# A change to a kernel

A Trainium2 kernel in raw Bass. Each change is traced through the code before it is run; then its result is given, and at the end why.

## The inputs

From the reference program:

~~~python
D_MODEL = 2048
BATCH = 1
SEQ = 256
DEPTH = 1
DEC_BATCH = 8
DEC_SEQ = 4
PAST_LEN = 256
PAGE_SIZE = 128
HEAD_DIM = 128
N_HEADS = D_MODEL // HEAD_DIM
H_A = N_HEADS // 2
H_M = N_HEADS - H_A
W_A = H_A * HEAD_DIM
W_M = H_M * HEAD_DIM
MIX_WIDTH = W_A + W_M
QK_M = 2 * W_M
N_IN = 3 * W_A + H_A + QK_M + 2 * W_M + 2 * H_M
D_FF = 128 * ((8 * D_MODEL // 3 + 127) // 128)
CONV_W = 4
MLSTM_CHUNK = 64
Q_BLOCK = 128
EPS = 1e-6
ATTN_SCALE = HEAD_DIM ** -0.5
kernel_name = 'fox_mlstm_parallel_heads_macaron_step'
~~~

The reference program's inputs, by name, type and shape:

~~~text
x_prompt: float32 [1, 256, 2048]
x_sample: float32 [8, 4, 2048]
cache_k: float32 [1, 20, 128, 8, 128]
cache_v: float32 [1, 20, 128, 8, 128]
cache_logf: float32 [1, 20, 128, 8]
state_conv: float32 [1, 8, 3, 2048]
state_C: float32 [1, 8, 8, 128, 128]
state_n: float32 [1, 8, 8, 128]
state_m: float32 [1, 8, 8]
page_table: int32 [8, 2]
g_ffn1: float32 [1, 2048]
w1_gate: float32 [1, 2048, 5504]
w1_up: float32 [1, 2048, 5504]
w1_down: float32 [1, 5504, 2048]
g_mix: float32 [1, 2048]
w_in: float32 [1, 2048, 7192]
b_fox_f: float32 [1, 8]
b_m_i: float32 [1, 8]
b_m_f: float32 [1, 8]
conv_w: float32 [1, 4, 2048]
conv_b: float32 [1, 2048]
g_q: float32 [1, 128]
g_k: float32 [1, 128]
g_out_a: float32 [1, 8, 128]
g_out_m: float32 [1, 8, 128]
w_out: float32 [1, 2048, 2048]
g_ffn2: float32 [1, 2048]
w2_gate: float32 [1, 2048, 5504]
w2_up: float32 [1, 2048, 5504]
w2_down: float32 [1, 5504, 2048]
~~~

## The kernel

This version passes the check below. Parts that the changes do not touch are left out, as marked.

~~~python
from contextlib import ExitStack
import concourse.bass as bass
from concourse import mybir
from concourse.alu_op_type import AluOpType as ALU
F32 = mybir.dt.float32
F32R = mybir.dt.float32r
I32 = mybir.dt.int32
ACT = mybir.ActivationFunctionType
AX = mybir.AxisListType
P = 128
D = 2048
KD = D // P
TP = 256
NB = 8
TS = 4
SM = NB * TS
T = TP + SM
H = 8
HD = 128
# ... lines 20 to 24 left out
SCALE = float(HD) ** -0.5
# ... lines 26 to 34 left out
NBANK = 8
# ... lines 36 to 38 left out
TT = [(0, P), (1, P), (2, SM)]
# ... lines 40 to 42 left out
        self.turn, self.index, self.real, self.tiles = turn, index, real, tiles
        self.turns = nk // SLOTS
        self.width = P * len(tiles)
def plan():
    turn, index, out = 0, 0, {}
# ... lines 48 to 56 left out
    for n, part in ((0, swiglu), (0, mixer), (1, ending)):
# ... lines 58 to 62 left out
def build(nc, A, O):
# ... lines 64 to 66 left out
    def sem(name):
        if name not in sems:
            sems[name] = ctx.enter_context(nc.semaphore(name))
        return sems[name]
# ... lines 71 to 81 left out
    ident, ones = t_("ident", [P, P]), t_("ones", [P, P])
# ... lines 83 to 88 left out
    seq_half, seq_rows, head_rows, strip = t_("seq_half", [P, 2]), t_("seq_rows", [P, SM]), t_("head_rows", [P, H]), t_("strip", [P, 4])
# ... lines 90 to 92 left out
    sel = t_("sel", [P, H, P], F32R)
    one_hot = t_("one_hot", [P, H, SM])
    vecs = t_("vecs", [P, 146])
    gq_scaled = t_("gq_scaled", [P, 1])
    w_gates_flat = t_("w_gates", [P, KD * 3 * H + H])
    w_gates = w_gates_flat[:, 0:KD * 3 * H].rearrange("p (k c) -> p k c", c=3 * H)
# ... lines 99 to 102 left out
    X = t_("X", [P, KD, T])
# ... lines 104 to 115 left out
    ps = ctx.enter_context(nc.psum_tensor("ps", [P, NBANK, 512], F32))
    V_FFN, V_MIX, V_CB, V_CW, V_GQ, V_GK, V_GA, V_GM = (0, 32), 16, 48, 64, 128, 129, 130, 138
# ... lines 118 to 137 left out
    kmn = r_("kmn", [P, 2, H * HD])
    qn = r_("qn", [P, H, SM])
    C1 = r_("C1", [P, NB, HD])
    qw = (r_("qw0", [P, H, SM]), qw1)
# ... lines 142 to 144 left out
    C_ring = [C0[:, :, :], C1[:, :, :]] + [w_raw[:, i, :].rearrange("p (b e) -> p b e", b=NB) for i in (2, 3)]
# ... lines 146 to 162 left out
    with scope_mixer:
# ... lines 164 to 166 left out
        with scope:
            qa, ka = l_("qa", [P, H, T]), l_("ka", [P, H, T])
# ... lines 169 to 171 left out
            neg_c_parts = l_("neg_hi", [P, TP], F32R), neg_c_r
# ... lines 173 to 198 left out
        with scope:
# ... lines 200 to 204 left out
            vmn = l_("vmn", [P, 3, H, HD + 1])
# ... lines 206 to 229 left out
    with scope:
        y_rows = l_("y_rows", [P, 3, D])
# ... lines 232 to 234 left out
    bank_done, banks_free = sem("bank_done"), sem("banks_free")
    small_loaded, pool_const = sem("small_loaded"), sem("pool_const")
    out_stored = sem("out_stored")
# ... lines 238 to 243 left out
    def wait_bank(eng, g, turn, gi, b):
        n = len(g.tiles)
        if b < n - 1:
            eng.wait_ge(bank_done, gi * (NBANK - 1) + (b + 1 if b < n - 2 else NBANK - 1))
# ... lines 248 to 259 left out
    def x_final(eng, i, t):
        if i == 0:
            eng.wait_ge(sem("xT_copied"), t + 1)
        else:
            g = groups["down0b" if i == 1 else "out_m"]
            eng.wait_ge(banks_free, NBANK + g.index * NBANK + t + 1)
    def y_part(t, q0, q1):
        n, c = TT[t][1], slice(q0 * 4 * P, q1 * 4 * P)
        out = O["y_prompt"][0, t * P:(t + 1) * P, c] if t < 2 else O["y_sample"].rearrange("b t d -> (b t) d")[:, c]
        return out, y_rows[0:n, t, c]
# ... lines 270 to 274 left out
    def _(sp):
# ... lines 276 to 319 left out
        def load_rows(part):
            c = X_COLS[part]
            for t in range(2):
                if part > 0 or t == 1:
                    sp.dma_start(x_rows[:, t, c], A["x_prompt"][0, t * P:(t + 1) * P, c]).then_inc(sem(f"x_loaded{part}"), 16)
            if part > 0:
                sp.dma_start(x_rows[0:SM, 2, c], A["x_sample"].rearrange("b t d -> (b t) d")[:, c]).then_inc(
                    sem(f"x_loaded{part}"), 16)
# ... lines 328 to 347 left out
        def load_state(h):
            sp.dma_start(C_ring[h % 4], A["state_C"][0, :, h, :, :].rearrange("b d e -> d b e")).then_inc(
                sem(f"C_loaded{h % 4}"), 16)
# ... lines 351 to 370 left out
        def values(p):
            pid = sp.value_load(pages_sb[0:1, p:p + 1], min_val=0, max_val=A["cache_v"].shape[1] - 1)
            sp.dma_start(v_page[p], A["cache_v"][0][bass.ds(pid, 1), :, :, :].rearrange("a s h d -> (a s) (h d)")
                         ).then_inc(v_loaded(p)[0], 16)
        def load_first_pages():
# ... lines 376 to 378 left out
            sp.wait_ge(banks_free, NBANK + G_A * NBANK)
            for p in range(3):
                keys(p)
        def load_pages():
# ... lines 383 to 385 left out
            for s in range(SLOTS):
                sp.wait_ge(w_hi_ready, groups["in_m"].turn * SLOTS + (s + 1))
                sp.wait_ge(w_lo_ready, groups["in_m"].turn * SLOTS + (s + 1))
# ... lines 389 to 398 stand in the diff
            sp.wait_ge(sem("new_keys"), 1)
            for p in range(10, NB * NPG):
                if p == 14:
                    sp.wait_ge(sem("o_done"), H)
                values(p)
        def state_traffic():
            def free_state(h):
                sp.wait_ge(sem(f"C_stored{h % 4}"), 16 * (h // 4 + 1))
            sp.wait_ge(banks_free, NBANK + G_O * NBANK)
# ... lines 408 to 412 left out
            for h in range(H):
                sp.wait_ge(sem("C_new"), h + 1)
                sp.dma_start(O["C_sample"][0, :, h, :, :].rearrange("b d e -> d b e"), C_ring[h % 4]).then_inc(
# ... lines 416 to 422 left out
            free_state(7)
        load_mixer("in_a", 4, wi, 0, before_last=load_first_pages)
        load_mixer("in_m", 3, wi, COL_M, load_pages)
# ... lines 426 to 434 stand in the diff
        nc.gpsimd.memset(ones[:, :], 1.0).then_inc(pool_const, 1)
        nc.gpsimd.memset(ident[:, :], 0.0).then_inc(pool_const, 1)
        nc.gpsimd.memset(w_gates_flat[:, KD * 3 * H:KD * 3 * H + H], 0.0)
        pool.wait_ge(pool_const, 2)
# ... lines 439 to 442 left out
        nc.gpsimd.affine_select(out=block4[:, :].rearrange("p (b t) -> p b t", t=TS),
                                in_=ones[0:SM, 0:SM].rearrange("p (b t) -> p b t", t=TS), compare_op=ALU.is_ge,
                                fill=0.0, base=0, pattern=[[-TS, NB], [0, TS]], channel_multiplier=1)
        nc.gpsimd.affine_select(out=ident[:, :], in_=ident[:, :], compare_op=ALU.not_equal, fill=1.0, base=0,
                                pattern=[[-1, P]], channel_multiplier=1).then_inc(pool_const, 1)
        pool.wait_ge(pool_const, 3)
        nc.gpsimd.affine_select(out=block4[:, :].rearrange("p (b t) -> p b t", t=TS),
                                in_=block4[:, :].rearrange("p (b t) -> p b t", t=TS), compare_op=ALU.is_ge,
                                fill=0.0, base=TS - 1, pattern=[[TS, NB], [0, TS]],
                                channel_multiplier=-1).then_inc(pool_const, 1)
        nc.gpsimd.affine_select(out=strip[:, :], in_=ones[:, 0:4], compare_op=ALU.is_ge, fill=0.0, base=0,
                                pattern=[[-SM, 4]], channel_multiplier=1).then_inc(pool_const, 1)
        pool.wait_ge(pool_const, 5)
        nc.gpsimd.affine_select(out=strip[:, :], in_=strip[:, :], compare_op=ALU.is_ge, fill=0.0, base=SM - 1,
                                pattern=[[SM, 4]], channel_multiplier=-1).then_inc(pool_const, 1)
# ... lines 458 to 475 left out
        def store(dst, src):
            pool.dma_start(dst, src).then_inc(out_stored, 16)
# ... lines 478 to 493 left out
        pool.wait_ge(banks_free, NBANK + G_A * NBANK)
# ... lines 495 to 513 left out
        for j in range(H, 2 * H):
            pool.wait_ge(sem("conv_used"), 2 * (j + 1))
            nc.gpsimd.tensor_scalar(ext[:, j, 0:T], ext[:, j, 0:T], SCALE, None, ALU.mult).then_inc(sem("km_ready"), 1)
# ... lines 517 to 521 left out
        for i in range(2):
            half = slice(16 * i, 16 * (i + 1))
# ... lines 524 to 537 left out
        pool.wait_ge(banks_free, NBANK + OUT_M.index * NBANK)
# ... lines 539 to 545 left out
        store(O["m_sample"][0].rearrange("b h -> h b"),
              m_row[:, TP:T].rearrange("h (b t) -> h b t", t=TS)[:, :, TS - 1])
        for t in range(3):
            pool.wait_ge(sem("y_rows_ready"), (1, 3, 2)[t])
            pool.wait_ge(sem("y_rows_ready_v"), (2, 1, 3)[t])
            store(*y_part(t, 0, 2))
        for t in range(3):
# ... lines 553 to 559 stand in the diff
            pool.wait_ge(sem(f"Cp_stored{b}"), 16 * (H // 2))
    TILE0 = {f"gu{n}{part}": 43 * n + f for n in (0, 1) for part, f in (("c", 0), ("a", 3), ("b", CHUNK))}
    HID0 = {"c": 0, "a": 3, "b": 0}
    NGRP = {"c": 1, "a": 5, "b": 5}
    EARLY = KD // 2
    @block.scalar
    def _(act):
        def split_hi(turn, slot, width):
# ... lines 568 to 570 left out
            nc.scalar.copy(w_hi[:, slot, 0:width], w_raw[:, slot, 0:width]).then_inc(w_hi_ready, 1)
# ... lines 572 to 589 left out
        def ya_operand_hi(h):
            act.wait_ge(sem("ya_scaled"), 1 + h + 1)
            nc.scalar.copy(ya_hi[:, h, :], ya[:, h, :]).then_inc(sem("xn_hi"), 1)
        def ym_operand_hi(h):
            act.wait_ge(sem("ym_scaled"), h + 1)
            nc.scalar.copy(ym_hi[:, h, :], vm[:, h, :]).then_inc(sem("xn_hi"), 1)
# ... lines 596 to 599 left out
        def x_hi(i, t):
# ... lines 601 to 607 left out
            nc.scalar.activation(X_OP[i][0][:, t, :], src, ACT.Copy,
                                 scale=vecs[:, gain:gain + 1]).then_inc(sem("xn_hi"), 1)
        def x_square_pair(m):
# ... lines 611 to 613 left out
            nc.scalar.activation(x_pairs[m][:, :, :], X[:, 2 * m:2 * m + 2, :], ACT.Square).then_inc(sem("x_squared"), 2)
        def x_square(i, t):
            x_final(act, i, t)
            if t >= 3:
                act.wait_ge(sem("x_added"), (KD - 1) * i + t - 2)
            elif i >= 1:
                act.wait_ge(sem("x_added"), (KD - 1) * i)
            nc.scalar.activation(x_acc if t == 0 else x_sq[t % 2], X[:, t, :], ACT.Square).then_inc(sem("x_squared"), 1)
# ... lines 622 to 690 left out
        act.wait_ge(pool_const, 1)
# ... lines 692 to 705 left out
        def natural_copy(dst, bank, i, made, name):
            t, half, n = i // 2, i % 2, TT[i // 2][1]
            act.wait_ge(sem(made), i + 1)
            nc.scalar.copy(dst[0:n, t, half * 512:half * 512 + 512], ps[0:n, bank, :]).then_inc(sem(name), 1)
        for i in range(1, 4):
            turn0 = g.turn + i * g.turns
            for kt in range(g.turns):
# ... lines 713 to 727 left out
                if i == 3 and kt == 0:
                    for j in range(4):
                        act.wait_ge(banks_free, NBANK + (g.index + 2) * NBANK + j + 1)
# ... lines 731 to 752 left out
        def pt_copy(h):
# ... lines 754 to 756 left out
            nc.scalar.copy(PT[:, h % 2, :], ps[:, 2 + h % 2, 0:384]).then_inc(sem("pt_ready"), 1)
# ... lines 758 to 775 left out
        nc.scalar.copy(PTs[:, :], ps[:, 0, :]).then_inc(sem("sample_pT_ready"), 1)
        nc.scalar.copy(PTn[:, :], ps[0:SM, 2, 256:512]).then_inc(sem("sample_pT_ready"), 1)
# ... lines 778 to 784 left out
        nc.scalar.activation(em_row[:, :], m_row[:, :], ACT.Exp, scale=-1.0).then_inc(sem("rows_exp"), 1)
# ... lines 786 to 806 left out
        def sigmoid(i):
            act.wait_ge(banks_free, NBANK + (IN_O.index + i + 1) * NBANK)
# ... lines 809 to 811 left out
        for step in range(16):
# ... lines 813 to 829 left out
            if step == 15:
                act.wait_ge(w_used, O_MOST)
                for i in range(2):
                    act.wait_ge(sem("kmsT_done"), i + 1)
                    nc.scalar.copy(kms[:, i * 512:(i + 1) * 512], ps[:, 7 - 2 * i, :]).then_inc(sem("kms_ready"), 1)
# ... lines 835 to 861 left out
        for step in range(4, 20):
# ... lines 863 to 883 left out
        act.wait_ge(out_stored, 18 * 16)
        swiglu(1)
        def y_copy(u):
# ... lines 887 to 892 stand in the diff
            if kt == g.turns + 2:
                y_copy(6)
            if kt == g.turns + 3:
                y_copy(8)
# ... lines 897 to 904 stand in the diff
        chain = [0]
        def link(ins):
            chain[0] += 1
            ins.then_inc(sem("dve_chain"), 1)
            dve.wait_ge(sem("dve_chain"), chain[0])
# ... lines 910 to 969 left out
        def out_add(g, i, tile):
            n = len(g.tiles)
            for b in range(n):
                wait_bank(dve, g, g.turn + i * g.turns, g.index + i, b)
                x = X[:, tile + b, :]
                nc.vector.tensor_tensor(x, ps[:, b, 0:T], x, ALU.add).then_inc(banks_free, 1 if b < n - 1 else NBANK + 1 - n)
# ... lines 976 to 986 left out
        def x_copy(t):
            dve.wait_ge(sem("xT_done"), t + 1)
            nc.vector.tensor_copy(X[:, t, :], ps[:, 1 + t if t < 4 else 6 + t % 2, 0:T]).then_inc(sem("xT_copied"), 1)
        def x_add(i, t):
            dve.wait_ge(sem("x_squared"), KD * i + t + 1)
            if t >= 2:
                dve.wait_ge(sem("x_added"), (KD - 1) * i + t - 1)
# ... lines 994 to 1000 left out
        def first_group(i, g):
# ... lines 1002 to 1016 left out
            for kt in range(1, g.turns):
# ... lines 1018 to 1036 left out
                    for t in range(4 * kt + 4, 4 * kt + 8):
                        x_lo(i, t)
                if i >= 1 and kt < 3:
                    for t in range(EARLY + 4 * kt - 4, EARLY + 4 * kt):
# ... lines 1041 to 1057 stand in the diff
                for pair in range(2):
                    split_pair(turn0 + kt, 2 * pair, g.width)
                    j, n = 2 * kt - 2 + pair, 2 * g.turns - 2
                    for t in range(j * EARLY // n, (j + 1) * EARLY // n):
# ... lines 1062 to 1064 left out
            residual(g, 1, scale)
            split_pair(turn0 + g.turns, 2, after)
        def first_half(g, scale):
            split_turns(g, g.turn, g.turns, UW)
            residual(g, 0, scale)
            split_pair(g.turn + g.turns, 2, UW)
        def swiglu(n):
            hid_hi, hid_lo = mem[n]["hid"]
            gate, up = mem[n]["gate"], mem[n]["up"]
            for part in "cab":
                g = groups[f"gu{n}{part}"]
# ... lines 1076 to 1081 stand in the diff
                        wait_bank(dve, g, turn0, i + g.index, 2 * j + 1)
                        freed = 2 if j < nj - 1 else NBANK - 2 * (nj - 1)
                        nc.vector.tensor_tensor(up[:, j, :], ps[:, 2 * j + 1, 0:T], rsx[:, :], ALU.mult).then_inc(
                            banks_free, freed)
                def hidden(i):
                    dve.wait_ge(banks_free, (i + g.index) * NBANK + 2 * NBANK)
# ... lines 1088 to 1101 left out
                if part == "c":
                    first_group(2 * n, g)
                    split_pair(g.turn + g.turns, 0, UW)
                    scaled(0, g.turn)
# ... lines 1106 to 1111 stand in the diff
                    turn0 = i * g.turns + g.turn
                    if (n, part) == (0, "a"):
                        split_turns_with_keys(g, turn0, i, UW)
# ... lines 1115 to 1134 left out
            else:
                split_turns(d, d.turn, d.turns, groups["down1c"].width)
                residual(d, 0, 0.5)
                split_pair(d.turn + d.turns, 2, groups["down1c"].width)
        def short_half(g, half, scale):
            turn0 = g.turn + half * g.turns
# ... lines 1141 to 1149 stand in the diff
                wait_bank(dve, g, half * g.turns + g.turn, half + g.index, b)
                x = X[:, half * NBANK + b, :]
                nc.vector.scalar_tensor_tensor(x, ps[:, b, 0:T], scale, x, ALU.mult, ALU.add).then_inc(banks_free, 1)
# ... lines 1153 to 1155 left out
        dve.wait_ge(pool_const, 4)
# ... lines 1157 to 1172 left out
        nc.vector.tensor_copy(sel[:, :, :], ident[:, 0:H].unsqueeze(2).to_broadcast([P, H, P])).then_inc(banks_free, NBANK)
        g = groups["gu0c"]
        dve.wait_ge(sem("vecT_done"), 1)
        nc.vector.tensor_copy(vecs[:, 0:KD], ps[:, 0, 0:KD]).then_inc(sem("g1_ready"), 1)
# ... lines 1177 to 1236 left out
        def k_norm(h):
            head_norm(h, ka[:, h, :], vecs[:, V_GK:V_GK + 1])(ka[:, h, :]).then_inc(sem("qk_normed"), 1)
        def q_norm(h):
            head_norm(H + h, qa[:, h, :], gq_scaled[:, :])(qa[:, h, :]).then_inc(sem("qk_normed"), 1)
        def c_out():
            dve.wait_ge(sem("c_done"), 1)
            link(nc.vector.tensor_copy(neg_c[0:H, :], ps[0:H, 6, 0:TP]))
            parts(neg_c[0:H, :], *(x[0:H, :] for x in neg_c_parts)).then_inc(sem("neg_c_ready"), 1)
        def in_a_out(i):
            for b in range(6):
                wait_bank(dve, g, g.turn + i * g.turns, g.index + i, b)
# ... lines 1248 to 1251 left out
                else:
                    ins.then_inc(banks_free, 1 if b < 5 else 3)
# ... lines 1254 to 1405 left out
        ins = nc.vector.tensor_copy(s_rows[:, 2, :], ws_row[:, TP:T])
# ... lines 1407 to 1436 left out
        for i in range(3):
# ... lines 1438 to 1448 left out
            for b in range(NBANK):
                wait_bank(dve, g, g.turn + i * g.turns, g.index + i, b)
                if i < 2:
                    j = i * H + b
                    nc.vector.tensor_tensor(ext[:, j, CW - 1:EXT], ps[:, b, 0:TP], rsx[:, 0:TP], ALU.mult)
                    nc.vector.tensor_tensor(
                        ext[:, j, EXT:EXTW].rearrange("p (b r) -> p b r", r=EXTS)[:, :, CW - 1:EXTS],
                        ps[:, b, TP:T].rearrange("p (b t) -> p b t", t=TS),
                        rsx[:, TP:T].rearrange("p (b t) -> p b t", t=TS), ALU.mult).then_inc(banks_free, 1)
                else:
                    nc.vector.tensor_tensor(vm[:, b, :], ps[:, b, 0:T], rsx[:, :], ALU.mult).then_inc(banks_free, 1)
            split_pair(g.turn + (i + 1) * g.turns, 2, width)
            if i < 2:
                dve.wait_ge(banks_free, NBANK + (g.index + i + 1) * NBANK)
# ... lines 1463 to 1474 left out
        def in_o_out(i):
            for b in range(4):
                wait_bank(dve, IN_O, IN_O.turn + i * IN_O.turns, IN_O.index + i, b)
                nc.vector.tensor_tensor(om[:, 4 * i + b, :], ps[:, b, 0:T], rsx[:, :],
                                        ALU.mult).then_inc(banks_free, 1 if b < 3 else 5)
        def k_weighted(i):
            t, half = i // 2, i % 2
            dve.wait_ge(sem("kT_done"), 6 + i + 1)
            nc.vector.tensor_tensor(
                kmn[:, t, half * 512:(half + 1) * 512].rearrange("p (h d) -> p h d", h=4),
                ps[:, (6, 7, 4, 6)[i], :].rearrange("p (h d) -> p h d", h=4),
                nat[:, 3 + t, 4 * half:4 * half + 4].unsqueeze(2).to_broadcast([P, 4, HD]), ALU.mult).then_inc(sem("kw_ready"), 1)
        def v_apart(i):
            dve.wait_ge(sem("vsT_done"), i + 1)
            nc.vector.tensor_tensor(
                v_seq[:, 4 * i:4 * i + 4, :, :],
                ps[:, 4 + i, :].rearrange("p (h e) -> p h e", h=4).unsqueeze(2).to_broadcast([P, 4, 2, HD]),
                seq_half[:, :].unsqueeze(1).unsqueeze(3).to_broadcast([P, 4, 2, HD]), ALU.mult).then_inc(sem("v_seq_ready"), 1)
        for step in range(16):
            if step >= 1:
                split_o(step + 1)
            if step == 0:
                nc.vector.memset(counts[SM:2 * SM, 0:P], 0.0)
                nc.vector.memset(conv_last[:, :, 3 + 3 * NB:SM], 0.0).then_inc(sem("conv_last"), 1)
                dve.wait_ge(banks_free, NBANK + IN_O.index * NBANK)
# ... lines 1500 to 1568 left out
        for i in range(2):
            ins = nc.vector.tensor_tensor(
                qn[:, :, halves[i]].rearrange("p h (b t) -> p h b t", t=TS),
                qw[i][:, :, halves[i]].rearrange("p h (b t) -> p h b t", t=TS),
                n0T[:, 32 * i:32 * (i + 1)].rearrange("p (b h) -> p h b", h=H).unsqueeze(3).to_broadcast([P, H, 4, TS]),
# ... lines 1574 to 1582 stand in the diff
            ins.then_inc(sem("C_new"), 1)
            if h >= 2:
                dve.wait_ge(sem(f"Cp_stored{h % 2}"), 16 * (h // 2))
            nc.vector.tensor_copy(Cp[:, h % 2, :], ps[:, 3, 256:256 + HD]).then_inc(sem("Cp_ready"), 1)
            nc.vector.tensor_copy(n_new[:, 0, h:h + 1], ps[:, 3, 256 + HD:257 + HD])
            nc.vector.tensor_copy(kmn[:, 0, h * HD:(h + 1) * HD], ps[:, 4, 256:256 + HD]).then_inc(sem("state_out"), 1)
            if h + 1 < H:
# ... lines 1590 to 1657 left out
        for step in range(13, 17):
# ... lines 1659 to 1673 left out
        dve.wait_ge(out_stored, 18 * 16)
        swiglu(1)
        def y_copy(u):
# ... lines 1677 to 1685 stand in the diff
                    banks_free, 1 if b < n - 1 else NBANK + 1 - n)
        g = groups["down1c"]
        for kt in range(1, 2 * g.turns):
            split_pair(g.turn + kt, 0, g.width)
            if kt == g.turns:
                down_add(g, 0, 8)
            if 2 <= kt <= 4:
                y_copy(2 * kt - 3)
# ... lines 1694 to 1702 stand in the diff
        def keep_busy(bank, n):
            for _ in range(n):
                mm(ps[:, bank, 0:P], ones[:, :], ones[:, :], start=True, stop=True)
        def turn_products(g, turn0, gi, kt, x_hi, x_lo, first, last, x_ready, between=None):
            for pair in range(2):
# ... lines 1708 to 1710 left out
                for b, c in enumerate(g.tiles):
                    if first and pair == 0:
                        pe.wait_ge(banks_free, gi * NBANK + (b + 1))
# ... lines 1714 to 1721 left out
                    elif last and pair == 1:
                        ins.then_inc(bank_done, 1 if b < len(g.tiles) - 2 else NBANK + 1 - len(g.tiles))
# ... lines 1724 to 1747 left out
        def first_group(i, g, x_hi, x_lo, x_ready):
# ... lines 1749 to 1754 left out
            if i == 0:
                pe.wait_ge(small_loaded, 16 * 16)
                pe.wait_ge(sem("xT_copied"), KD)
# ... lines 1758 to 1760 left out
                mm(ps[:, 6, 192:224], spread[:, :], ident[0:SM, 0:SM], start=True, stop=True).then_inc(sem("vecT_done"), 1)
            def sum_of_squares():
                pe.wait_ge(banks_free, NBANK + g.index * NBANK)
                pe.wait_ge(sem("x_added"), (KD - 1) * (i + 1))
# ... lines 1765 to 1781 left out
        def spread_row(out, h, parts, start=True, stop=True, rows=sel):
            n = parts[0].shape[0]
            mm(out, rows[0:n, h, :], parts[0], start=start, stop=False)
            return mm(out, rows[0:n, h, :], parts[1], start=False, stop=stop)
        def head_sums(i0, bank, heads):
            for j in heads:
                pe.wait_ge(sem("sq_ready"), i0 + j + 1)
                r = j % 4 * SM
                mm(ps[r:r + SM, bank, 0:T], one_hot[:, j // 4, :], sq_ring[(i0 + j) % 4], start=j < 4, stop=True,
                   skip_group_check=True).then_inc(sem("sum_done"), 1)
# ... lines 1792 to 1799 left out
        pe.wait_ge(pool_const, 1)
        keep_busy(7, 7)
        pe.wait_ge(pool_const, 4)
        pe.wait_ge(sem("g1_loaded"), 16)
        tr(ps[:, 0, 0:KD], g1_rows[:, :], ident[0:KD, 0:KD]).then_inc(sem("vecT_done"), 1)
# ... lines 1805 to 1811 stand in the diff
        first_group(1, g, xm_hi, xm_lo, xr)
        lf = lambda t, kind, n=P: LF[0:n, t, kind * H:(kind + 1) * H]
        def gates():
            pe.wait_ge(sem("w_gates_scaled"), 1)
            for k in range(KD):
                r = k % 4 * SM
                ins = mm(ps[r:r + SM, 6, 0:T], w_gates_flat[:, k * 3 * H:k * 3 * H + SM], X[:, k, :], start=k < 4, stop=True,
                         skip_group_check=True)
# ... lines 1820 to 1825 left out
        def k_spread(h):
# ... lines 1827 to 1830 left out
            spread_row(ps[:, 6 + h % 2, 0:T], h, [x[:, 1, :] for x in qk_parts], rows=sel_apart).then_inc(sem("spread_done"), 1)
        def q_spread(h):
# ... lines 1833 to 1835 left out
            spread_row(ps[:, 6 + h % 2, 0:T], h, [x[:, 0, :] for x in qk_parts], rows=sel_apart).then_inc(sem("spread_done"), 1)
# ... lines 1837 to 1880 left out
        def natural(src, bank0, made, read=None):
            for i in range(6):
                (t, n), half = TT[i // 2], i % 2
                if read:
                    pe.wait_ge(sem(read), i + 1)
                for j in range(4):
                    ins = tr(ps[0:n, bank0 + i, j * P:(j + 1) * P], src(4 * half + j, t * P, n), ident[:, :])
                ins.then_inc(sem(made), 1)
        add = dict(start=False, stop=True, skip_group_check=True)
# ... lines 1890 to 1899 stand in the diff
                r = h % 4 * SM
                ins = mm(ps[r:r + SM, 1, 384 + h // 4 * SM:384 + (h // 4 + 1) * SM], qa[:, h, TP:T], ka[:, h, TP:T],
                         start=h < 4, stop=True, skip_group_check=True)
            ins.then_inc(sem("new_keys"), 1)
            pe.wait_ge(sem("nl_ready"), 1)
            for g2 in range(2):
                r = slice(g2 * P, (g2 + 1) * P)
# ... lines 1907 to 1925 left out
        def values(h):
            pe.wait_ge(sem("pt_ready"), h + 1)
            if h >= 1:
                pe.wait_ge(sem("ya_ready"), h)
            mm(ps[:, 4, 0:TP], vn[:, 0, h * HD:(h + 1) * HD], PT[:, h % 2, 0:TP], start=True, stop=True)
            mm(ps[:, 4, P:TP], vn[:, 1, h * HD:(h + 1) * HD], PT[:, h % 2, TP:384], start=False, stop=True,
               skip_group_check=True).then_inc(sem("o_done"), 1)
# ... lines 1933 to 1941 left out
        pe.wait_ge(banks_free, G_M * NBANK + 1)
# ... lines 1943 to 1964 left out
        def ya_sum(j):
            pe.wait_ge(sem("sq_ready"), SUM_Y + j + 1)
            mm(ps[0:H, 5, 0:TP], one_hot[:, j, 0:H], sq_ring[(SUM_Y + j) % 4][:, 0:TP], start=j == 0, stop=True,
               skip_group_check=True).then_inc(sem("sum_done"), 1)
        gi_ = lambda t, n=P: G[0:n, t, 2 * H:3 * H]
        for bank, up, one, up4 in ((3, neg_upper, neg_ones, neg_upper4), (4, upper, ones, upper4)):
# ... lines 1971 to 2023 left out
        def s_spread(i):
            pe.wait_ge(banks_free, NBANK + IN_O.index * NBANK)
# ... lines 2026 to 2106 left out
        def scores(h):
            if h >= 1:
                pe.wait_ge(sem("w_ready"), h)
            else:
                pe.wait_ge(banks_free, G_O * NBANK + 2)
# ... lines 2112 to 2121 left out
        pe.wait_ge(banks_free, NBANK + G_O * NBANK)
        pe.wait_ge(sem("kw_ready"), 4)
        pe.wait_ge(sem("kms_ready"), 2)
        pe.wait_ge(sem("qw_ready"), 1)
        add = dict(start=False, skip_group_check=True)
        def head_sum(h):
# ... lines 2128 to 2149 stand in the diff
            if h >= 1:
                pe.wait_ge(sem("sq_ready"), SUM_M + h)
            else:
                pe.wait_ge(sem("ws_ready"), 1)
            pe.wait_ge(sem("ya_scaled"), 1 + h)
            spread_row(ps[:, 2, TP:2 * TP], h, [x[:, 0:TP] for x in ya_root_parts])
            W = Wt[:, h % 2, :]
            mm(ps[:, 2, 0:TP], vmn[:, 0, h, 0:HD], W[:, 0:TP], start=True, stop=True)
            mm(ps[:, 2, P:TP], vmn[:, 1, h, 0:HD], W[:, TP:384], stop=True, **add).then_inc(sem("num_done"), 1)
            for c, cols, w in ((0, slice(0, TP), W[:, 0:TP]), (1, slice(P, TP), W[:, TP:384])):
# ... lines 2160 to 2165 stand in the diff
        for h in range(H):
            mm(ps[0:SM, 7, TP:TP + SM], one_hot[0:SM, h, :], Ws[:, h, :], stop=True, **add)
        head_sum(H - 1)
        pe.wait_ge(sem("state_out"), H)
        for h in range(H):
            mm(ps[:, 6, h * SM:(h + 1) * SM], vmn[0:SM, 2, h, 0:HD], Ws[:, h, :], start=h == 0, stop=True, skip_group_check=True)
        for h in range(H):
            mm(ps[:, 6, h * SM:(h + 1) * SM], kmn[:, 0, h * HD:(h + 1) * HD], seq_rows[:, :], stop=True, **add)
        tr(ps[0:NB * H, 6, 256:256 + HD], n_new[:, 1:1 + NB, :].rearrange("p b h -> p (b h)"), ident[:, :])
        tr(ps[0:H, 6, 256 + HD:512], n_new[:, 0, :], ident[:, :]).then_inc(sem("edges_done"), 1)
# ... lines 2176 to 2185 left out
        def ym_spread(h):
# ... lines 2187 to 2190 left out
            spread_row(ps[:, 6 + h % 2, 0:T], h, [x[:, :] for x in ym_root_parts]).then_inc(sem("spread_done"), 1)
# ... lines 2192 to 2203 left out
        for g, i, step0 in ((OUT_A, 0, 0), (OUT_B, 0, 4), (OUT_B, 1, 8)):
            for kt in range(g.turns):
                turn_products(g, g.turn + i * g.turns, g.index + i, kt, ya_hi, ya_lo, kt == 0, kt == g.turns - 1, ya_ready,
                              lambda step, b: beside_out(step0 + step, b))
        pe.wait_ge(sem("ym_scaled"), H)
        for i in range(2):
            for kt in range(OUT_M.turns):
                turn_products(OUT_M, OUT_M.turn + i * OUT_M.turns, OUT_M.index + i, kt, ym_hi, ym_lo, kt == 0,
                              kt == OUT_M.turns - 1, ym_ready)
        swiglu(1)
# ... lines 2214 to 2236 stand in the diff
         ("C_prompt", (1, 1, H, HD, HD)), ("n_prompt", (1, 1, H, HD)), ("m_prompt", (1, 1, H)),
         ("k_sample", (1, NB, TS, H, HD)), ("v_sample", (1, NB, TS, H, HD)), ("logf_sample", (1, NB, TS, H)),
         ("conv_sample", (1, NB, CW - 1, QK)), ("C_sample", (1, NB, H, HD, HD)), ("n_sample", (1, NB, H, HD)),
# ... lines 2240 to 2255 left out
~~~

## The check

Each version is built for the chip and then run in the instruction-level simulator with its race detector on. The run must end, and the outputs must be finite and agree with the reference within bounds. A version can fail by a data race, a semaphore race, a deadlock, NaN or inf, wrong values, a read of memory that it has not written, or a refusal by the build. The simulator fills memory that was never written with NaN and refuses most reads of bytes that still belong to an earlier tile. The race detector takes semaphore waits and drains, with what follows from them, as order. Queue order serves between TensorE's matmuls and transposes, except in the row-tile case below; on another engine it does not order a compute instruction's write after an earlier compute instruction's read, whatever the distance. It also counts as data races, when nothing orders them, two engines on one PSUM bank and 32-partition quadrant, reads included; two matmuls from different row tiles of one tiling mode into one bank and quadrant; and two Pool instructions in which different Q7 cores both read or both write the same 16 partitions, the cores being counted from each operand's start partition. A wait on an engine's compute instruction covers its earlier compute instructions. Most reads of SBUF or PSUM bytes last written under another tensor's name are refused, padding included.

## Change 1, to the kernel above

~~~diff
--- before.py
+++ after.py
@@ -389,10 +389,9 @@
                 values(3 + s)
             for p in range(KRING, NB * NPG):
                 keys(p)
-                if p == 6:
-                    sp.wait_ge(out_stored, 6 * 16)
-                if p in (6, 8, 10):
-                    values((p - 6) // 2)
+            sp.wait_ge(out_stored, 6 * 16)
+            for p in range(3):
+                values(p)
             for p in range(7, 10):
                 sp.wait_ge(sem("sT_done"), (12, 13, 16)[p - 7])
                 values(p)
@@ -426,9 +425,11 @@
         load_mixer("in_o", 2, wi, COL_M + 3 * UW)
         load_out()
         load_swiglu(1)
-        for u in (9, 11):
-            sp.wait_ge(sem("y_rows_ready_v"), u // 2 + 1)
-            sp.dma_start(*y_part(u % 3, 3, 4)).then_inc(sem("y_stored"), 16)
+        sp.wait_ge(sem("y_rows_ready_v"), 6)
+        sp.dma_start(*y_part(0, 3, 4)).then_inc(sem("y_stored"), 16)
+        sp.wait_ge(sem("y_rows_ready"), 9)
+        sp.dma_start(*y_part(2, 3, 4)).then_inc(sem("y_stored"), 16)
+        sp.wait_ge(sem("y_stored"), 3 * 16)
     SUM_QK, SUM_Y, SUM_M = 0, 16, 24
     @block.gpsimd
     def _(pool):
@@ -553,7 +554,6 @@
             pool.wait_ge(sem("y_rows_ready_v" if t == 1 else "y_rows_ready"), (6 + t) // 2 + 1)
             store(*y_part(t, 2, 3))
         pool.wait_ge(out_stored, 16 * (6 + 2 + 8 + 2 + 6))
-        pool.wait_ge(sem("y_stored"), 3 * 16)
         for b in range(4):
             pool.wait_ge(sem(f"C_stored{b}"), 16 * (H // 4))
         for b in range(2):
@@ -887,6 +887,10 @@
             act.wait_ge(sem("y_rows_done"), u + 1)
             (t, n), q = TT[u % 3], u // 3
             nc.scalar.copy(y_rows[0:n, t, q * 512:(q + 1) * 512], ps[0:n, 4 + u % 4, :]).then_inc(sem("y_rows_ready"), 1)
+        def y_half(t, half):
+            act.wait_ge(sem("y_rows_done"), 10 + t + 3 * half)
+            n, c = TT[t][1], 2 * half * P
+            nc.scalar.copy(y_rows[0:n, t, 1536 + c:1792 + c], ps[0:n, 5 + t if half == 0 else (4, 0, 1)[t], c:c + 2 * P]).then_inc(sem("y_rows_ready"), 1)
         g = groups["down1c"]
         for kt in range(1, 2 * g.turns):
             split_pair(g.turn + kt, 0, g.width)
@@ -897,8 +901,10 @@
             split_pair(g.turn + kt, 2, g.width)
             if kt <= 3:
                 y_copy(2 * kt - 2)
-        y_copy(10)
-        act.wait_ge(sem("y_rows_ready"), 10 // 2 + 1)
+        for half in range(2):
+            y_half(1, half)
+            y_half(2, half)
+        act.wait_ge(sem("y_rows_ready"), 8)
         act.dma_start(*y_part(1, 3, 4)).then_inc(sem("y_stored"), 16)
     @block.vector
     def _(dve):
@@ -1041,17 +1047,18 @@
                         x_lo(i, t)
             dve.wait_ge(sem("x_summed"), i + 1)
             link(rsqrt_mean((0, 1, 5)[i], rsx[:, :], rs[:, 0, :], xt[:, 0, :], ps[:, 7, 0:T], D))
-            if i == 0:
-                dve.wait_ge(sem("vecT_done"), 2)
-                link(nc.vector.tensor_copy(vecs[:, KD:146], ps[:, 6, KD:146]))
-                nc.vector.tensor_copy(seq_half[:, :], ps[:, 6, 160:162])
-                dve.wait_ge(pool_const, 6)
-                nc.vector.tensor_tensor(seq_rows[:, :].rearrange("p (g j t) -> p g j t", g=2, j=4),
-                                        ps[:, 6, 192:224].rearrange("p (g j t) -> p g j t", g=2, j=4),
-                                        strip[:, :].unsqueeze(1).unsqueeze(3).to_broadcast([P, 2, 4, TS]), ALU.mult)
-                nc.vector.tensor_scalar(gq_scaled[:, :], vecs[:, V_GQ:V_GQ + 1], SCALE, None, ALU.mult)
-                nc.vector.tensor_tensor(w_gates, w_gates, vecs[:, V_MIX:V_MIX + KD].unsqueeze(2).to_broadcast([P, KD, 3 * H]),
-                                        ALU.mult).then_inc(sem("w_gates_scaled"), 1)
+        def small_vectors():
+            dve.wait_ge(sem("vecT_done"), 2)
+            link(nc.vector.tensor_copy(vecs[:, KD:146], ps[:, 6, KD:146]))
+            nc.vector.tensor_copy(seq_half[:, :], ps[:, 6, 160:162])
+            dve.wait_ge(pool_const, 6)
+            nc.vector.tensor_tensor(seq_rows[:, :].rearrange("p (g j t) -> p g j t", g=2, j=4),
+                                    ps[:, 6, 192:224].rearrange("p (g j t) -> p g j t", g=2, j=4),
+                                    strip[:, :].unsqueeze(1).unsqueeze(3).to_broadcast([P, 2, 4, TS]), ALU.mult)
+        def vectors_scaled():
+            nc.vector.tensor_scalar(gq_scaled[:, :], vecs[:, V_GQ:V_GQ + 1], SCALE, None, ALU.mult)
+            nc.vector.tensor_tensor(w_gates, w_gates, vecs[:, V_MIX:V_MIX + KD].unsqueeze(2).to_broadcast([P, KD, 3 * H]),
+                                    ALU.mult).then_inc(sem("w_gates_scaled"), 1)
         def last_half(i, g, scale, after):
             turn0 = g.turn + g.turns
             for kt in range(1, g.turns):
@@ -1076,6 +1083,8 @@
                 t0, f0, nj = TILE0[f"gu{n}{part}"], HID0[part], len(g.tiles) // 2
                 def scaled(i, turn0):
                     for j in range(nj):
+                        if (n, part, j) == (0, "c", 2):
+                            small_vectors()
                         wait_bank(dve, g, turn0, i + g.index, 2 * j)
                         nc.vector.tensor_tensor(gate[:, j, :], ps[:, 2 * j, 0:T], rsx[:, :], ALU.mult).then_inc(
                             sem("gate_scaled"), 1)
@@ -1106,6 +1115,7 @@
                     split_pair(g.turn + g.turns, 2, UW)
                     hidden(0)
                     if n == 0:
+                        vectors_scaled()
                         turn_page(0)
                     continue
                 with dve.Fori(0, NGRP[part]) as i:
@@ -1141,9 +1151,9 @@
             with dve.Fori(1, g.turns) as kt:
                 for s in range(SLOTS):
                     split_lo(turn0 + kt, s, g.width)
-            residual(g, half, scale, range(0, 2))
+            residual(g, half, scale, range(0, 1))
             split_pair(turn0 + g.turns, 0, UW)
-            residual(g, half, scale, range(2, NBANK))
+            residual(g, half, scale, range(1, NBANK))
             split_pair(turn0 + g.turns, 2, UW)
         def residual(g, half, scale, banks=range(NBANK)):
             for b in banks:
@@ -1574,9 +1584,10 @@
                 ALU.mult)
         ins.then_inc(sem("qn_ready"), 1)
         for h in range(H):
-            dve.wait_ge(sem("dC_done"), h + 1)
-            dve.wait_ge(sem("qC_done"), h + 1)
-            for b in range(NB):
+            dve.wait_ge(sem("dC_done"), 2 * h + 1)
+            for b in (1, 2, 3, 5, 6, 7, 0, 4):
+                if b == 0:
+                    dve.wait_ge(sem("dC_done"), 2 * h + 2)
                 x, c = C_ring[h % 4][:, b, :], TS * b + TS - 1
                 ins = nc.vector.scalar_tensor_tensor(x, x, s_all[:, h, 0, c:c + 1],
                                                      ps[:, 3 + b % 4, b // 4 * HD:(b // 4 + 1) * HD], ALU.mult, ALU.add)
@@ -1677,9 +1688,13 @@
             dve.wait_ge(sem("y_rows_done"), u + 1)
             (t, n), q = TT[u % 3], u // 3
             nc.vector.tensor_copy(y_rows[0:n, t, q * 512:(q + 1) * 512], ps[0:n, 4 + u % 4, :]).then_inc(sem("y_rows_ready_v"), 1)
-        def down_add(g, i, tile):
+        def y_half(half):
+            dve.wait_ge(sem("y_rows_done"), 10 + 3 * half)
+            c = 2 * half * P
+            nc.vector.tensor_copy(y_rows[:, 0, 1536 + c:1792 + c], ps[:, 5 - half, c:c + 2 * P]).then_inc(sem("y_rows_ready_v"), 1)
+        def down_add(g, i, tile, banks=range(4)):
             n = len(g.tiles)
-            for b in range(n):
+            for b in banks:
                 wait_bank(dve, g, g.turn + i * g.turns, g.index + i, b)
                 x = X[:, tile + b, :]
                 nc.vector.scalar_tensor_tensor(x, ps[:, b, 0:T], 0.5, x, ALU.mult, ALU.add).then_inc(
@@ -1694,9 +1709,10 @@
             split_pair(g.turn + kt, 2, g.width)
             if kt == g.turns + 2:
                 y_copy(7)
-        down_add(g, 1, 12)
-        y_copy(9)
-        y_copy(11)
+        down_add(g, 1, 12, range(0, 3))
+        y_half(0)
+        down_add(g, 1, 12, range(3, 4))
+        y_half(1)
     @block.tensor
     def _(pe):
         mm, tr = nc.tensor.matmul, nc.tensor.transpose
@@ -1805,7 +1821,7 @@
         keep_busy(7, 5)
         for t in range(4):
             x_transpose(t)
-        keep_busy(7, 12)
+        keep_busy(7, 9)
         swiglu(0)
         g = groups["in_a"]
         xr = (sem("xn_ready"), 16)
@@ -1890,10 +1906,12 @@
         def scores(h):
             if h >= 2:
                 pe.wait_ge(sem("s_masked"), h - 1)
-            for q, c0, c1 in ((0, 0, P), (1, P, 384)):
-                out, n = ps[:, h % 2, c0:c1], c1 - c0
-                mm(out, qa[:, h, q * P:(q + 1) * P], ka[:, h, 0:n], start=True, stop=False)
-                ins = spread_row(out, h, [x[:, 0:n] for x in neg_c_parts], start=False)
+            blocks = [(q, ps[:, h % 2, c0:c1], c1 - c0) for q, c0, c1 in ((0, 0, P), (1, P, 384))]
+            for q, out, n in blocks:
+                mm(out, qa[:, h, q * P:(q + 1) * P], ka[:, h, 0:n], start=q == 0, stop=False, skip_group_check=True)
+            for q, out, n in blocks:
+                for x in neg_c_parts:
+                    ins = mm(out, sel[:, h, :], x[:, 0:n], start=False, stop=x is neg_c_parts[1], skip_group_check=True)
             ins.then_inc(sem("s_done"), 1)
         def new_keys():
             for h in range(H):
@@ -2128,22 +2146,23 @@
             pe.wait_ge(sem("sq_ready"), SUM_M + h + 1)
             mm(ps[2 * SM:3 * SM, 7, 0:TP], one_hot[:, h, :], sq_ring[(SUM_M + h) % 4][:, 0:TP], start=h == 0, stop=True,
                skip_group_check=True).then_inc(sem("sum_done"), 1)
-        for h in range(H):
+        def state_products(h):
             hd = slice(h * HD, (h + 1) * HD)
             if h >= 1:
                 pe.wait_ge(sem("state_out"), h)
-            mm(ps[:, 3, 256:257 + HD], kmn[:, 0, hd], vmn[:, 0, h, :], start=True, stop=False)
-            mm(ps[:, 3, 256:257 + HD], kmn[:, 1, hd], vmn[:, 1, h, :], start=False, stop=True)
+            pe.wait_ge(sem(f"C_loaded{h % 4}"), 16 * (h // 4 + 1))
+            for b in range(NB):
+                r = slice(b % 4 * SM, (b % 4 + 1) * SM)
+                mm(ps[r, 4, 256:256 + HD], qw[b // 4][:, h, :], C_ring[h % 4][:, b, :], start=b < 4, stop=True,
+                   skip_group_check=True)
             for j in range(4):
                 r = slice(j * SM, j * SM + 8)
                 ins = mm(ps[:, 3 + j, 0:TP], kms[r, hd], v_seq[r, h, :, :], start=True, stop=True)
             ins.then_inc(sem("dC_done"), 1)
-            pe.wait_ge(sem(f"C_loaded{h % 4}"), 16 * (h // 4 + 1))
-            for b in range(NB):
-                r = slice(b % 4 * SM, (b % 4 + 1) * SM)
-                ins = mm(ps[r, 4, 256:256 + HD], qw[b // 4][:, h, :], C_ring[h % 4][:, b, :], start=b < 4, stop=True,
-                         skip_group_check=True)
-            ins.then_inc(sem("qC_done"), 1)
+            mm(ps[:, 3, 256:257 + HD], kmn[:, 0, hd], vmn[:, 0, h, :], start=True, stop=False)
+            mm(ps[:, 3, 256:257 + HD], kmn[:, 1, hd], vmn[:, 1, h, :], start=False, stop=True).then_inc(sem("dC_done"), 1)
+        state_products(0)
+        for h in range(H):
             if h + 1 < H:
                 scores(h + 1)
             pe.wait_ge(sem("w_ready"), h + 1)
@@ -2160,6 +2179,8 @@
                 mm(ps[c * SM:(c + 1) * SM, 7, cols], one_hot[:, h, :], w, start=h == 0, stop=True, skip_group_check=True)
             if h >= 1:
                 head_sum(h - 1)
+            if h + 1 < H:
+                state_products(h + 1)
         pe.wait_ge(sem("qn_ready"), 1)
         for h in range(H):
             mm(ps[0:SM, 7, TP:TP + SM], one_hot[:, h, :], qn[:, h, :], stop=True, **add)
@@ -2214,23 +2235,35 @@
         g, hr = groups["down1c"], (sem("hid_ready"), 43 + CHUNK)
         def y_transposes(u):
             (t, n), q = TT[u % 3], u // 3
-            pe.wait_ge(banks_free, (g.index if u < 6 else g.index + 1 if u < 9 else g.index + 2) * NBANK + NBANK)
+            pe.wait_ge(banks_free, (g.index if u < 6 else g.index + 1) * NBANK + NBANK)
             if u >= 4:
                 pe.wait_ge(sem("y_rows_ready" if u % 2 == 0 else "y_rows_ready_v"), (u - 4) // 2 + 1)
             for j in range(4):
                 ins = tr(ps[0:n, 4 + u % 4, j * P:(j + 1) * P], X[:, q * 4 + j, t * P:t * P + n], ident[:, :])
             ins.then_inc(sem("y_rows_done"), 1)
+        def y_last(half):
+            for j in (2 * half, 2 * half + 1):
+                pe.wait_ge(banks_free, (g.index + 1) * NBANK + NBANK + j + 1)
+                for t, n in TT:
+                    if j == 0:
+                        pe.wait_ge(sem("y_rows_ready" if t == 1 else "y_rows_ready_v"), (3, 4, 4)[t])
+                    if j == 2 and t == 0:
+                        pe.wait_ge(sem("y_rows_ready"), 5)
+                    ins = tr(ps[0:n, 5 + t if half == 0 else (4, 0, 1)[t], j * P:(j + 1) * P], X[:, 12 + j, t * P:t * P + n], ident[:, :])
+                    if j % 2 == 1:
+                        ins.then_inc(sem("y_rows_done"), 1)
         def beside_first(step, b):
             if 1 <= step <= 6 and b == 3:
                 y_transposes(step - 1)
         def beside_second(step, b):
             if 2 <= step <= 4 and b == 3:
                 y_transposes(step + 4)
+            if step == 2 * g.turns - 1 and b == 2:
+                y_last(0)
         for i, beside in ((0, beside_first), (1, beside_second)):
             for kt in range(g.turns):
                 turn_products(g, g.turn + i * g.turns, g.index + i, kt, *mem[1]["hid"], kt == 0, kt == g.turns - 1, hr, beside)
-        for u in range(9, 12):
-            y_transposes(u)
+        y_last(1)
     ctx.close()
 _OUTS = [("y_prompt", (1, TP, D)), ("y_sample", (NB, TS, D)), ("k_prompt", (1, 1, TP, H, HD)),
          ("v_prompt", (1, 1, TP, H, HD)), ("logf_prompt", (1, 1, TP, H)), ("conv_prompt", (1, 1, CW - 1, QK)),
~~~

### Trace

1. Hunks in order.
- a. SP `load_pages`: `values(0..2)` and the `out_stored >= 96` wait move behind the whole `keys` loop.
- b. SP tail: stores now wait on `y_rows_ready_v >= 6` and `y_rows_ready >= 9`; SP takes the final `y_stored >= 48` wait.
- c. Pool loses its `y_stored` wait.
- d, e. ACT `y_half(t, half)`: half-width copies from banks 6, 7, 0, 1 into `y_rows`; its store waits on `y_rows_ready >= 8`.
- f, g, h. DVE: the reads of bank 6 become `small_vectors()`, called in `scaled` at j = 2; `vectors_scaled()` runs after `hidden(0)`.
- i. `short_half`: residual banks split 1 + 7.
- j. DVE state loop: `dC_done` counts 2 per head, `qC_done` is dropped, the order of b changes.
- k, l. DVE `y_half` from banks 5, 4; `down_add` split into banks 0-2 and 3.
- m. `keep_busy(7, 9)`.
- n. PE `scores`: one `start` per bank.
- o, p. PE `state_products(h)` reordered and issued at the end of trip h-1.
- q. PE `y_last(half)` replaces transposes u = 9..11.

2. Tail counters. `y_rows_done` is 9 after u = 0..8. `y_last(0)` adds 10, 11, 12 (t = 0, 1, 2 at j = 1) and `y_last(1)` adds 13, 14, 15. ACT waits `10 + t + 3 * half` = 11, 12, 14, 15; DVE waits 10 and 13. Each matches its producer. ACT copies u = 0, 2, 4, 6, 8 give `y_rows_ready` 5, then (1,0) = 6, (2,0) = 7, (1,1) = 8, (2,1) = 9. DVE copies u = 1, 3, 5, 7 give 4, then 5 and 6. The store of t = 1 waits for 8, t = 2 for 9, t = 0 for 6 on the DVE counter. Three stores give `y_stored` 48. Pool's waits for q = 2 (4, 4, 5) concern u = 6, 7, 8 and are unchanged.

3. Banks and columns in `y_last`. Half 0 writes banks 5, 6, 7, columns 0:256. Half 1 writes banks 4, 0, 1, columns 256:512. Readers take `c:c + 2 * P` with c = 0 or 256, and DVE reads bank `5 - half` = 5, 4. These agree. Are the previous readers finished?
- Bank 5 held u = 5 (DVE copy 3): the wait is `y_rows_ready_v >= 3`.
- Bank 6 held u = 6 (ACT copy 4): `y_rows_ready >= 4`.
- Bank 7 held u = 7 (DVE copy 4): `y_rows_ready_v >= 4`.
- Bank 4 held u = 8 (ACT copy 5): `y_rows_ready >= 5`.
- Banks 0 and 1 were read by `down_add`; j = 2 waits on `banks_free` base + 3, with base = `(g.index + 1) * NBANK + NBANK`, which covers b = 0, 1, 2.

The X tiles 12..15 are covered by base + j + 1; b = 3 adds `NBANK + 1 - n` = 5, reaching base + 8 ≥ base + 4. ACT and DVE never read the same bank in this tail.

4. Can `y_last(0)` deadlock? It is issued at the last step with b = 2 and waits for base + 1 and base + 2, the `down_add` of b = 0 and 1. With n = 4, `wait_bank` needs `gi * 7 + 1` and `gi * 7 + 2`. The increments are `1 if b < len(g.tiles) - 2`, so b = 0 and b = 1 supply both, and both were issued before b = 2. No cycle forms whether `between` runs before or after the b = 2 matmuls; that call is left out. DVE then waits for b = 2 (value 7) before `y_half(0)`, and PE reaches b = 2 without needing `y_half(0)`. The wait for b = 3 (lines 248 on) is left out.

5. `state_products`, accumulation. Bank 4 first takes qC in columns 256:384, with `start=b < 4` per quadrant and b = 4..7 adding. The j = 1 matmul into columns 0:256 then starts on bank 4. The Trainium skill, "PSUM — Partial Sum Buffer", states that a first matmul clears written-bits and not data, and that matmuls complete in program order. The qC sums are finished and survive. In bank 3, j = 0 writes 0:256, then the pair at 256:385 starts and accumulates. Values hold.

6. Do DVE and PE meet on a bank? After count 2h+1, DVE reads b = 1, 2, 3, 5, 6, 7, which are banks 4, 5, 6, while PE writes only bank 3. b = 0 and 4 read bank 3 after `dC_done >= 2h + 2`, as do the later `Cp` and `n_new` copies. The in-place update of `C_ring[h % 4]` follows count 2h+1, which covers the earlier qC matmuls that read it. For h = 7 the waits are 15 and 16, the total issued. `state_products(h + 1)` still waits on `state_out >= h + 1`, and it stands at the same place in the PE stream as the old head of trip h+1.

7. Row tiles. The four j matmuls use `kms[r]` from partitions 0, 32, 64, 96 into banks 3..6, one bank per row tile. The new neighbours are full-height matmuls: qC (K = 128, M = 32) before j = 1 in bank 4, and `kmn`/`vmn` (K = 128) after j = 0 in bank 3. The check counts a race only between different row tiles of one tiling mode. The 8-row matmuls and the 128-row ones are different modes, so queue order serves here.

8. `scores`. q = 0 starts and clears the bits of bank h % 2 on all four quadrants (M = 128). q = 1 without start finds columns 128:384 clear and overwrites. Four `sel` matmuls then add. `sel[:, h, :]` uses all 128 rows; `sel` is written on all partitions, and the old `spread_row` took n from `neg_c_parts[0]`, shape [P, TP], so also 128. Operands are identical.

9. `small_vectors`. Can PE overwrite bank 6 before it is read? With nj = 3, j = 0 and 1 free 2 + 2, and j = 2 frees `NBANK - 4` = 4, covering bank 6. The three reads are issued before the j = 2 `up` multiply whose increment therefore covers them. The printed lines do not give the tile count of `gu0c`. `TILE0` offsets 0 and 3 give 3 hidden tiles, so banks 0..5, and the call fires. The `link` orders `vecs` before `vectors_scaled`. `w_gates_scaled` is waited on only in `gates()`, far later. The padding columns are untouched. `vecs[:, KD:146]` is now written slightly later; `hidden` is partly left out, and the next gains are used at i = 1, behind `x_final` on later `banks_free` counts.

10. `load_pages`. The value loads of pages 0..2 now follow keys up to 15. A cycle needs some `keys(p)` to wait on PE work that consumes value pages 0..2. The bodies of `keys` and of the value consumers are left out. The printed waits show values 7..9 issued after `sT_done` 12, 13, 16, so score work runs through all 16 pages before values 9 to 15 are issued. That points to keys not depending on values. The `out_stored >= 96` wait still precedes the writes.

11. Hunks i and m. `residual` still covers banks 0..7 once, with one increment each. The earlier `split_pair(…, 0, UW)` needs PE progress in the current group only as far as the left-out lines say. `keep_busy` changes only a count.

12. Weighing. No printed line gives a certain fault. The riskiest new access is the transpose into banks 0 and 1 in `y_last(1)`, closed by `pe.wait_ge(banks_free, (g.index + 1) * NBANK + NBANK + j + 1)` at j = 2. Residual risks are a bank 3 or 4 race from the reordered matmuls and a cycle through `keys`. The forecast is a pass.

Verdict before the run: it passes the check (chance of passing: 77 in 100).

### Result

The version passed the check. It also gave the right result on a Trainium2 chip.

## Why change 1 passed

A near version failed with a data race:

~~~text
PsumBankConflict: PSUM bank conflict (core 0): DVE READ(ps) and the earlier PE WRITE(ps) both use PSUM bank 3, partitions 0-31, and nothing orders them: the earlier instruction is PE instruction #9592 and engine DVE is only synchronized with PE instructions through #9590.
Prior Instruction I-12958 :  PE Matmult out=[dt.float32@ps_set+1792:[[4096, 128], [1, 129]]] in=[dt.float32@vmn_set+1032:[[3096, 128], [1, 129]], dt.float32@kmn_set+1024:[[2048, 128], [1, 128]]] start_tensor_calc=False stop_tensor_calc=True tile_size=(128, 128) tile_position=(0, 0)  update:S[dC_done]++1
[cut]
~~~

From that version to this one (the hunks that bear on the fault; 10 others are left out):

~~~diff
--- before.py
+++ after.py
@@ -1583,10 +1586,11 @@
         for h in range(H):
             dve.wait_ge(sem("dC_done"), 2 * h + 1)
-            for b in range(NB):
+            for b in (1, 2, 3, 5, 6, 7, 0, 4):
+                if b == 0:
+                    dve.wait_ge(sem("dC_done"), 2 * h + 2)
                 x, c = C_ring[h % 4][:, b, :], TS * b + TS - 1
                 ins = nc.vector.scalar_tensor_tensor(x, x, s_all[:, h, 0, c:c + 1],
                                                      ps[:, 3 + b % 4, b // 4 * HD:(b // 4 + 1) * HD], ALU.mult, ALU.add)
             ins.then_inc(sem("C_new"), 1)
-            dve.wait_ge(sem("dC_done"), 2 * h + 2)
             if h >= 2:
                 dve.wait_ge(sem(f"Cp_stored{h % 2}"), 16 * (h // 2))
~~~

The tightest place is PSUM bank 3 in the state loop. `state_products(h)` raises `dC_done` to 2h+1 after the four `kms`/`v_seq` matmuls. It then writes `ps[:, 3, 256:257 + HD]` with the `kmn`/`vmn` pair, and raises 2h+2 on the second. DVE reads `ps[:, 3 + b % 4, ...]`, so b = 0 and b = 4 read bank 3. The order `(1, 2, 3, 5, 6, 7, 0, 4)` puts them last, behind `dve.wait_ge(sem("dC_done"), 2 * h + 2)`.

The near version ran `range(NB)` with that wait after the loop. The message names the write, I-12958: offset 1792 = 3 × 512 + 256, 129 columns, `kmn_set+1024` and `vmn_set+1032`, which is the second matmul of the pair for h = 0. DVE was synchronized only through #9590, two PE instructions before #9592, which fits count 1. The message as printed does not name the read; it is likely b = 0, columns 0:128.

The columns are disjoint, but the rule goes by bank and quadrant. The message says so, and the Trainium skill, "PSUM — Partial Sum Buffer", states that two engines in one bank and quadrant collide even at different addresses. In the original kernel the pair came before the only `dC_done` increment.

The trace in hindsight. Step 6 decided it, tying b = 0 and 4 to `dC_done >= 2h + 2`. Two statements are false. Step 6, "PE writes only bank 3": PE can also reach the printed writes to banks 2 and 7; neither is among 4, 5, 6. Step 3, "ACT and DVE never read the same bank": both read banks 0, 1, 4 and 7, ordered through the PE waits before the transposes. Steps 4, 9, 10 and 11 rested on left-out lines, and step 10 guessed. The run ended with no race reported, which settles the cycle through `keys` and, for the checker, the reordered matmuls in banks 3 and 4. Step 12 ranked `y_last(1)` above bank 3.

To carry over. When a TensorE increment moves ahead of matmuls that used to precede it, list the PSUM banks and quadrants those later matmuls write, and check that every access by another engine to such a bank and quadrant that relied on that increment is ordered behind them, here by a wait for the later count, even where the columns differ.
